# A change to a kernel

A Trainium2 kernel in raw Bass. Each change is traced through the code before it is run; then its result is given, and at the end why.

## The inputs

From the reference program:

~~~python
D_MODEL = 1024
BATCH = 1
SEQ = 128
DEPTH = 1
DEC_BATCH = 1
DEC_SEQ = 1024
PAST_LEN = 128
GRID_W = 64
N_DIR = 2
N_DN_HEADS = 8
DN_HEAD_DIM = 128
D_DN = N_DN_HEADS * DN_HEAD_DIM
D_RG = 1024
N_RG_BLOCKS = 8
RG_BLOCK = D_RG // N_RG_BLOCKS
D_MIX = D_DN + D_RG
CONV_W = 4
CONV_PAD_L = 2
CONV_PAD_R = CONV_W - 1 - CONV_PAD_L
CHUNK = 64
RG_C = 8.0
EPS = 1e-6
OFF_Z = 3 * D_DN
OFF_B = 4 * D_DN
OFF_A = OFF_B + N_DIR * N_DN_HEADS
OFF_RX = OFF_A + N_DIR * N_DN_HEADS
OFF_RG = OFF_RX + D_RG
D_IN = OFF_RG + D_RG
kernel_name = 'hybrid_deltanet_rglru_diffusion_step'
_drawn_inputs = setup_inputs
def setup_inputs(seed: int = 0) -> dict:
    key = jax.random.key(seed)
    ks = jax.random.split(key, 23)
    f32 = jnp.float32
    nrm = lambda k, shape, s: s * jax.random.normal(k, shape, f32)
    L = DEPTH
    dt = jnp.exp(jax.random.uniform(ks[14], (L, N_DIR, N_DN_HEADS), f32, math.log(1e-3), math.log(1e-1)))
    u = jax.random.uniform(ks[22], (L, N_DIR, D_RG), f32, 0.9, 0.999)
    log_sig = jnp.log(u) / RG_C
    return {
        'x_prompt': nrm(ks[0], (BATCH, SEQ, D_MODEL), 1.0),
        'x_sample': nrm(ks[1], (DEC_BATCH, DEC_SEQ, D_MODEL), 1.0),
        'state_delta': nrm(ks[2], (DEC_BATCH, L, N_DIR, N_DN_HEADS, DN_HEAD_DIM, DN_HEAD_DIM), 0.3),
        'state_rglru': nrm(ks[3], (DEC_BATCH, L, N_DIR, D_RG), 0.5),
        'c': nrm(ks[4], (DEC_BATCH, D_MODEL), 1.0),
        'c_ctx': nrm(ks[5], (D_MODEL,), 1.0),
        'ada_w': nrm(ks[6], (L, D_MODEL, 3 * D_MODEL), D_MODEL ** -0.5),
        'ada_b': nrm(ks[7], (L, 3 * D_MODEL), 0.02),
        'pre_norm_w': 1.0 + nrm(ks[8], (L, D_MODEL), 0.02),
        'post_norm_w': 1.0 + nrm(ks[9], (L, D_MODEL), 0.02),
        'w_in': nrm(ks[10], (L, D_MODEL, D_IN), D_MODEL ** -0.5),
        'w_out': nrm(ks[11], (L, D_MIX, D_MODEL), D_MIX ** -0.5),
        'dn_conv_w': nrm(ks[12], (L, CONV_W, 3 * D_DN), CONV_W ** -0.5),
        'dn_a_log': jnp.log(jax.random.uniform(ks[13], (L, N_DIR, N_DN_HEADS), f32, 1.0, 16.0)),
        'dn_dt_bias': dt + jnp.log(-jnp.expm1(-dt)),
        'dn_norm_w': 1.0 + nrm(ks[15], (L, DN_HEAD_DIM), 0.02),
        'rg_conv_w': nrm(ks[16], (L, CONV_W, D_RG), CONV_W ** -0.5),
        'rg_conv_b': nrm(ks[17], (L, D_RG), 0.01),
        'rg_w_r': nrm(ks[18], (L, N_DIR, N_RG_BLOCKS, RG_BLOCK, RG_BLOCK), RG_BLOCK ** -0.5),
        'rg_b_r': nrm(ks[19], (L, N_DIR, D_RG), 0.01),
        'rg_w_i': nrm(ks[20], (L, N_DIR, N_RG_BLOCKS, RG_BLOCK, RG_BLOCK), RG_BLOCK ** -0.5),
        'rg_b_i': nrm(ks[21], (L, N_DIR, D_RG), 0.01),
        'rg_lam': log_sig - jnp.log(-jnp.expm1(log_sig)),
    }
def setup_inputs(seed=0):
    import zlib
    import numpy as np
    out = dict(_drawn_inputs(seed))
    spreads = {}
    factors = {'state_delta': 4.599,
     'state_rglru': 5.957,
     'post_norm_w': 15.892,
     'dn_norm_w': 27.297,
     'rg_conv_b': 3.656,
     'rg_b_r': 44.057,
     'rg_b_i': 8.0}
    for name, (base, spread) in spreads.items():
        noise = np.random.default_rng([zlib.crc32(name.encode()), seed]).standard_normal(out[name].shape)
        drawn = base * np.exp(spread * noise) if base else spread * noise
        out[name] = __import__('jax').numpy.asarray(drawn.astype(out[name].dtype))
    for name, factor in factors.items():
        out[name] = (out[name] * factor).astype(out[name].dtype)
    return out
~~~

## The kernel

This version passes the check below. Parts that the changes do not touch are left out, as marked.

~~~python
import math
from contextlib import ExitStack
import numpy as np
import concourse.bass as bass
from concourse import mybir
ALU = mybir.AluOpType
ACT = mybir.ActivationFunctionType
AX = mybir.AxisListType
F32 = mybir.dt.float32
F32R = mybir.dt.float32r
P = 128
D = 1024
# ... lines 13 to 39 left out
        self.sem, self.before, self.per_head = sem, before, per_head
    def at(self, head, n):
        return head * self.per_head + (self.before + n)
# ... lines 43 to 61 left out
def hybrid_layer(nc, x_prompt, x_sample, state_delta, state_rglru, c, c_ctx, ada_w, ada_b, pre_norm_w,
# ... lines 63 to 66 left out
    with ctx:
# ... lines 68 to 94 left out
        at, off = {}, 0
# ... lines 96 to 211 left out
        w_loaded = [Count(sem("w_loaded0"), 4, 3), Count(sem("w_loaded1"), 5, 3)]
        w_hi_made = Count(sem("w_hi_made"), 9, 6)
        w_lo_made = Count(sem("w_lo_made"), 9, 6)
# ... lines 215 to 316 left out
        def _(sp):
# ... lines 318 to 334 left out
            def load_w(slot, src):
                sp.dma_start(w_raw[:, slot], src).then_inc(w_loaded[slot].sem, 16)
# ... lines 337 to 545 left out
        def _(pe):
# ... lines 547 to 592 left out
            def split_product(out, first, last, slot, k, cols):
                pe.matmul(out, w_hi[:, slot, k], hT_hi[:, k, cols], start=first, stop=False)
                pe.matmul(out, w_hi[:, slot, k], hT_lo[:, k, cols], start=False, stop=False)
                return pe.matmul(out, w_lo[:, slot, k], hT_hi[:, k, cols], start=False, stop=last)
# ... lines 597 to 610 left out
            def project_first(tile):
                pe.wait_ge(w_lo_made.sem, tile + 2)
# ... lines 613 to 619 left out
            def project(first, count, b):
                for u in range(first, first + count):
                    j, g, k = u // 24, u % 24 // 8, u % 8
                    n = u // 8
                    if u % 24 == 0:
                        pe.wait_ge(w_lo_made.sem, w_lo_made.at(b, j + 1))
                    if k == 0:
                        if n == 0:
                            pe.wait_ge(proj_taken.sem, proj_taken.prev(b, 18))
                        elif n == 1:
                            pe.wait_ge(gate_tanh.sem, gate_tanh.at(b, 12))
                        elif n == 14:
                            pe.wait_ge(gate_tanh.sem, gate_tanh.next(b, 3))
                        elif n >= 15:
                            pe.wait_ge(proj_taken.sem, proj_taken.at(b, n))
                        else:
                            pe.wait_ge(proj_taken.sem, proj_taken.at(b, n - 1))
                    o, w = GROUPS[g]
                    mm = split_product(proj_bank(n)[:, 0:w], k == 0, k == KT - 1, j % 2, k, slice(o, o + w))
                    if k == KT - 1:
                        mm.then_inc(projected.sem, 1)
            pe.wait_ge(w_lo_made.sem, 1)
            project_ba(0)
            pe.wait_ge(w_lo_made.sem, 2)
# ... lines 644 to 691 left out
            def phase_a(b, first=False):
# ... lines 693 to 699 left out
                project(48 if first else IN_SCAN, 3, b)
# ... lines 701 to 703 left out
                for f, bank in enumerate(SCORE_BANKS):
# ... lines 705 to 710 left out
                    mm.then_inc(scored.sem, 1)
                    if f == 2:
                        project(51 if first else IN_SCAN + 3, 5, b)
                if first:
                    project(56, 32, b)
                else:
                    project(IN_SCAN + 8, 80 - IN_SCAN, b)
                pe.wait_ge(silued.sem, silued.at(b, 5))
                pe.wait_ge(scores_taken.sem, scores_taken.next(b, 28))
                pe.wait_ge(turn_taken.sem, turn_taken.next(b, 12))
                turn(v_conv, (2, 3, 4))
                if not first:
                    turn_o(b)
                project(88, 24, b)
                pe.wait_ge(wg_in.sem, wg_in.next(b, 4) * 16)
                pe.wait_ge(conv_done.sem, conv_done.at(b, 3))
                for i in range(3):
                    gate(i, b)
                pe.wait_ge(turn_taken.sem, turn_taken.next(b, 21))
                turn(qT, (2, 3, 4))
                project(112, 8, b)
            def q32(d, b, first_unit, units):
                pe.wait_ge(unblocked.sem, unblocked.at(b, d + 1))
                project(first_unit, units, b - 1)
                for c in range(NCH):
                    for n in range(2):
                        k, r = 2 * n + d, 2 * n + 1 - d
                        mm = pe.matmul(banks[Q32_BANKS[d][n]][blk(r), BLK * c:BLK * c + BLK], nmat[blk(k), NCH * d + c, blk(r)],
                                       diagonals(d)[1][blk(k), NCH * d + c, :], start=True, stop=True)
                        if c == NCH - 1:
                            mm.then_inc(Q_done.sem, 1)
            def join32(d, b, first_unit, units):
                pe.wait_ge(Q_taken.sem, Q_taken.at(b, 2 * d + 2))
                project(first_unit, units, b - 1)
                for c in range(NCH):
                    for n in range(2):
                        k, r = 2 * n + d, 2 * n + 1 - d
                        bank, diagonal = banks[JOIN32_BANKS[d][n]], diagonals(d)[0][blk(r), NCH * d + c, :]
                        mm = pe.matmul(bank[blk(k), BLK * c:BLK * c + BLK], Q32[blk(r), c, :], diagonal, start=True, stop=True)
                        if n == d:
                            mm = pe.matmul(bank[blk(r), BLK * c:BLK * c + BLK], diagonal, Q32[blk(r), c, :], start=True, stop=True)
                        if c == NCH - 1:
                            mm.then_inc(dZ_done.sem, 1)
            def q64(d, b, first_unit, units):
                own, other = HALVES[d], HALVES[1 - d]
                pe.wait_ge(dZ_taken.sem, dZ_taken.at(b, 3 * d + 3))
                pe.wait_ge(Zt_placed.sem, Zt_placed.at(b, 2 * d + 2))
                project(first_unit, units, b - 1)
                for bank, (first, n) in zip(Q64_BANKS[d], PARTS):
                    for i in range(n):
                        m = NCH * d + first + i
                        mm = pe.matmul(banks[bank][other, 64 * i:64 * i + 64], nmat[own, m, other], Zt[own, m, own],
                                       start=True, stop=True)
                    mm.then_inc(Q_done.sem, 1)
            def join64(d, b, first_unit, units):
                own, other = HALVES[d], HALVES[1 - d]
                pe.wait_ge(Z_placed.sem, Z_placed.at(b, 4 * d + 4))
                pe.wait_ge(Q_taken.sem, Q_taken.at(b, 6 + 2 * d))
                project(first_unit, units, b - 1)
                for p, (bank, (first, n)) in enumerate(zip(JOIN64_BANKS[d], PARTS)):
                    for i in range(n):
                        mm = pe.matmul(banks[bank][own, 64 * i:64 * i + 64], Q64[other, first + i, :],
                                       Z[other, NCH * d + first + i, other], start=True, stop=True)
                    mm.then_inc(dZ_done.sem, 1)
            def later_gate(i, b):
                d, of_input, (o, n) = i // 6, i % 6 // 3, GROUPS[i % 3]
                pe.wait_ge(gate_tanh.sem, gate_tanh.at(b, i - 1 if i == 3 else i))
                pe.matmul(gate_bank(i)[:, 0:n], wg[:, 2 * of_input + d], xf[:, o:o + n], start=True, stop=True)\
                  .then_inc(gated.sem, 1)
# ... lines 780 to 802 stand in the diff
                def fill(count):
                    if not last:
                        project(cursor[0], count, b)
                    cursor[0] += count
                def gate_product(k, half):
                    mm = pe.matmul(banks[half][0:2, :], silu_c_late[:, :, k], adaw_gate[:, k, 512 * half:512 * half + 512],
                                   start=(k == 0), stop=(k == KT - 1))
                    if k == KT - 1:
                        mm.then_inc(gate_done, 1)
                pe.wait_ge(dZ_taken.sem, dZ_taken.at(b, 10))
                if last:
                    pe.wait_ge(gate_in, 16 * 4)
                for step in range(NCH):
                    chunk = (step, step if step == 0 else NCH - step)
                    if step:
                        for d in range(DIRS):
                            if step == 1:
                                pe.wait_ge(S_in.sem, S_in.at(b, 2) * 16)
                            else:
                                pe.wait_ge(S_made.sem, S_made.at(b, 2 * step - 2 + d + 1))
                            pe.matmul(banks[2 + d][:, 0:P], kT[:, col(chunk[d]):col(chunk[d]) + P], S[:, d],
                                      start=True, stop=True).then_inc(KS_done.sem, 1)
                        for d in range(DIRS):
                            pe.wait_ge(o_made.sem, o_made.at(b, 1 if step == 1 else 2 * step - 2 + d))
                            pe.matmul(banks[6 + d][:, 0:P], qT[:, col(chunk[d]):col(chunk[d]) + P], S[:, d],
                                      start=True, stop=True).then_inc(qS_done.sem, 1)
                        fill(1)
                        if last and step == 1:
                            pe.wait_ge(proj_taken.sem, proj_taken.prev(b, 18))
                        if last:
                            gate_product(step - 1, 0)
                    for d in range(DIRS):
                        if step:
                            pe.wait_ge(rhs_made.sem, rhs_made.at(b, 2 * step - 2 + d + 1))
                        rhs = rhs_v[:, d] if step else vtok[:, 0]
                        pe.matmul(banks[2 + d][:, P:2 * P], Z[:, d * NCH + chunk[d]], rhs, start=True, stop=True)\
                          .then_inc(solved.sem, 1)
                    fill(1)
                    if step < 2:
                        later_gate(10 + step, b)
                    if last and step == 1:
                        pe.wait_ge(gate_tanh.sem, gate_tanh.at(b, 12))
                    if last and step:
                        gate_product(step - 1, 1)
                    if step < NCH - 1:
                        for d in range(DIRS):
                            pe.wait_ge(vnew_made.sem, vnew_made.at(b, 4 * step + d + 1))
                            if step == 1 and d == 0:
                                pe.wait_ge(S_made.sem, S_made.at(b, 2))
                            pe.matmul(banks[4 + d][:, 0:P], ktok[:, chunk[d]], vd[:, d], start=True, stop=True)\
                              .then_inc(S_done.sem, 1)
                    fill(SCAN_FILLS[step] - (2 if step else 1))
                    for d in range(DIRS):
                        pe.wait_ge(vnew_made.sem, vnew_made.at(b, 4 * step + (2 if step < NCH - 1 else 0) + d + 1))
                        if step:
                            pe.wait_ge(qS_taken.sem, qS_taken.at(b, 2 * step - 2 + d + 1))
                        pe.matmul(banks[6 + d if step else 6][:, P:2 * P], decay[:, d * NCH + chunk[d]], vt[:, d],
                                  start=(step > 0 or d == 0), stop=(step > 0 or d == 1)).then_inc(stepped.sem, 1)
            phase_a(-1, first=True)
            for h in range(HEADS - 1):
                joins(h)
                scan(h)
                phase_a(h)
            joins(HEADS - 1, last=True)
            scan(HEADS - 1, last=True)
            turn_o(HEADS - 1)
            pe.wait_ge(oz_made.sem, oz_made.at(HEADS - 1, 4))
            pe.wait_ge(rg_scanned.sem, rg_scanned.at(HEADS - 1, 6))
            pe.transpose(banks[7][0:16, 0:P], hc[:, 244:260], ident).then_inc(states_turned, 1)
# ... lines 872 to 894 left out
        def _(act):
# ... lines 896 to 915 left out
            def high_w(slot, loaded):
                act.wait_ge(w_loaded[slot].sem, loaded)
                act.activation(w_hi[:, slot], w_raw[:, slot], ACT.Copy).then_inc(w_hi_made.sem, 1)
            high_w(1, 16)
# ... lines 920 to 938 left out
            for g in range(len(GROUPS)):
# ... lines 940 to 943 left out
                if g == 0:
                    high_w(0, 16)
# ... lines 946 to 951 left out
            def take_projection(n, b):
                j, g = n // 3, n % 3
                o, w = GROUPS[g]
                act.wait_ge(projected.sem, projected.at(b, n + 1))
                if j < 4:
                    if g == 0:
                        act.wait_ge(conv_done.sem, conv_done.at(b, j + 1))
                    act.activation(raw[:, j % 2, 2 + o:2 + o + w], proj_bank(n)[:, 0:w], ACT.Copy).then_inc(proj_taken.sem, 1)
                else:
                    if g == 0 and j == 4:
                        act.wait_ge(oz_made.sem, oz_made.at(b, 4))
                    elif g == 0:
                        act.wait_ge(rg_out_made.sem, rg_out_made.at(b, 2))
                    act.activation((sz, sg)[j - 4][:, o:o + w], proj_bank(n)[:, 0:w], ACT.Copy).then_inc(proj_taken.sem, 1)
# ... lines 966 to 968 left out
            high_w(1, 32)
# ... lines 970 to 976 left out
            high_w(0, 32)
# ... lines 978 to 985 left out
            high_w(1, 48)
# ... lines 987 to 991 left out
            high_w(0, 48)
# ... lines 993 to 1000 left out
                d, of_input, (o, n) = i // 6, i % 6 // 3, GROUPS[i % 3]
                to, bias = (RC, bi_h) if of_input else (late_rate if d else RA, br_h)
                act.wait_ge(gated.sem, gated.at(b, i + 1))
                act.activation(to[:, o:o + n], gate_bank(i)[:, 0:n], ACT.Tanh, scale=0.5, bias=bias[:, d:d + 1])\
                   .then_inc(gate_tanh.sem, 1)
            def gain_root(d, b):
                act.wait_ge(rg_u_made.sem, rg_u_made.at(b, d + 1))
                act.activation(RB, RB, ACT.Sqrt, scale=0.25).then_inc(rg_root.sem, 1)
            def exp_decay(m, b):
                if m == 0:
                    act.wait_ge(head_cols_made.sem, head_cols_made.next(b, 1))
                if m % NCH == 0:
                    act.wait_ge(masked.sem, masked.next(b, m // NCH + 1))
                act.activation(Zt[:, m], Zt[:, m], ACT.Exp, bias=hcv["ncum"][:, m // NCH, m % NCH:m % NCH + 1])\
                   .then_inc(decay_exped.sem, 1)
            def phase_a(b, first=False):
                for n in range(3):
                    act.wait_ge(turned.sem, turned.next(b, n + 1))
                    ps = banks[2 + n]
                    act.activation(ktok[:, 3 * n:3 * n + 3], ps[:, 0:3 * P].rearrange("p (c d) -> p c d", d=P),
                                   ACT.Copy).then_inc(turn_taken.sem, 1)
                    for i in range(3):
                        c1 = 3 * n + i
                        act.activation(k_squares[:, P * c1:P * c1 + P], ps[:, P * i:P * i + P], ACT.Square,
                                       accum_out=hcc["ssk"][:, c1:c1 + 1]).then_inc(turn_taken.sem, 1)
                if first:
                    for m in range(INST):
                        exp_decay(m, b)
                else:
                    take_projection(4, b)
                    act.wait_ge(o_made.sem, o_made.at(b, 17))
                    act.wait_ge(rg_out_made.sem, rg_out_made.at(b, 1))
                    square_o(b)
                act.wait_ge(ss_done.sem, ss_done.next(b, 1))
                act.activation(hcc["rkinv"], hcc["ssk"], ACT.Sqrt).then_inc(rk_root.sem, 1)
                if not first:
                    take_projection(5, b)
                act.wait_ge(proj_taken.sem, proj_taken.at(b, 6))
                act.wait_ge(rg_out_made.sem, rg_out_made.at(b, 1))
                act.activation(v_conv, raw[:, 1, 0:TW], ACT.Copy, scale=convw[:, 0, bd(b + 17, 1)]).then_inc(v_begun.sem, 1)
                take_projection(6, b)
                act.wait_ge(scores_taken.sem, scores_taken.next(b, 28))
                for q in range(4):
                    act.activation(block_in[blk(q), 0:NCH, :], nmat[blk(q), 0:NCH, blk(q)], ACT.Copy).then_inc(block_copied.sem, 1)
                if not first:
                    act.wait_ge(o_meaned.sem, o_meaned.at(b, 1))
                    act.activation(hcc["rstd"], hcc["rstd"], ACT.Sqrt).then_inc(o_rooted.sem, 1)
                high_w(1, (w_loaded[1].at(b, 2) if not first else 4) * 16)
                take_projection(7, b)
                act.wait_ge(conv_done.sem, conv_done.at(b, 4))
                act.activation(v_conv, v_conv, ACT.Silu, scale=2.0).then_inc(silued.sem, 1)
                take_projection(8, b)
                high_w(0, w_loaded[0].at(b, 3) * 16)
                for n in (9, 10):
                    take_projection(n, b)
                act.wait_ge(rk_root.sem, rk_root.next(b, 1))
                for n in range(3):
                    act.wait_ge(turned.sem, turned.next(b, 3 + n + 1))
                    for i in range(3):
                        c1 = 3 * n + i
                        act.activation(vtok[:, c1], banks[2 + n][:, P * i:P * i + P], ACT.Copy,
                                       scale=hcc["rkinv"][:, c1:c1 + 1]).then_inc(turn_taken.sem, 1)
                take_projection(11, b)
                high_w(1, w_loaded[1].at(b, 3) * 16)
                for n in (12, 13):
                    take_projection(n, b)
                act.wait_ge(head_cols_made.sem, head_cols_made.next(b, 4))
                if not first:
                    act.wait_ge(o_turned.sem, o_turned.at(b, 3))
# ... lines 1070 to 1075 stand in the diff
                    act.wait_ge(turned.sem, turned.next(b, 6 + n + 1))
                    for i in range(3):
# ... lines 1078 to 1084 stand in the diff
                act.activation(RC, RA, ACT.Square).then_inc(rg_t_made.sem, 1)
            def joins(b, last=False):
                def place_Zt(d):
                    act.wait_ge(unblocked.sem, unblocked.at(b, d + 1))
                    m = head_part(d)
                    for q in (2 * d, 2 * d + 1):
                        act.activation(Zt[blk(q), m, blk(q)], diagonals(d)[1][blk(q), m, :], ACT.Copy).then_inc(Zt_placed.sem, 1)
                def take_join32(d):
                    m = head_part(d)
                    for n in range(2):
                        k, r, bank = 2 * n + d, 2 * n + 1 - d, banks[JOIN32_BANKS[d][n]]
                        act.wait_ge(dZ_done.sem, dZ_done.at(b, 2 * d + n + 1))
                        act.activation(Z[blk(k), m, blk(r)], bank[blk(k), 0:NCH * BLK].rearrange("p (c i) -> p c i", i=BLK),
                                       ACT.Copy).then_inc(dZ_taken.sem, 1)
                        if n == d:
                            act.activation(Zt[blk(r), m, blk(k)], bank[blk(r), 0:NCH * BLK].rearrange("p (c i) -> p c i", i=BLK),
                                           ACT.Copy).then_inc(dZ_taken.sem, 1)
                def take_join64(d):
                    own, other = HALVES[d], HALVES[1 - d]
                    for p, (bank, (first, n)) in enumerate(zip(JOIN64_BANKS[d], PARTS)):
                        act.wait_ge(dZ_done.sem, dZ_done.at(b, 5 + 2 * d + p))
                        act.activation(Z[own, head_part(d, first, n), other],
                                       banks[bank][own, 0:64 * n].rearrange("p (c i) -> p c i", i=64), ACT.Copy).then_inc(dZ_taken.sem, 1)
                act.wait_ge(Zt_cleared.sem, Zt_cleared.at(b, 1))
                place_Zt(0)
                place_Zt(1)
# ... lines 1111 to 1119 stand in the diff
                take_gate(7, b)
# ... lines 1121 to 1137 stand in the diff
                for step in range(NCH):
                    chunk = (step, step if step == 0 else NCH - step)
                    for to, scale in ((vd, "Pdec"), (vt, "Pk")):
                        if to is vd and step == NCH - 1:
                            continue
                        for d in range(DIRS):
                            act.wait_ge(solved.sem, solved.at(b, 2 * step + d + 1))
                            c1 = slice(chunk[d], chunk[d] + 1)
                            act.activation(to[:, d], banks[2 + d][:, P:2 * P], ACT.Copy, scale=hcv[scale][:, d, c1])\
                               .then_inc(vnew_made.sem, 1)
                    if step == 0:
                        act.wait_ge(rg_u_made.sem, rg_u_made.at(b, 2))
                        take_gate(9, b)
                        take_gate(10, b)
                    if step == 1:
                        take_gate(11, b)
                    if not last:
                        for m in range(DECAYS_TO[step], DECAYS_TO[step + 1]):
                            exp_decay(m, b)
                    if step == 2 and not last:
                        high_w(1, w_loaded[1].at(b, 1) * 16)
                    if step == 4:
                        gain_root(1, b)
                    done[1] += SCAN_FILLS[step]
                    while 8 * (done[0] + 1) <= done[1]:
                        if not last and done[0] < 4:
                            take_projection(done[0], b)
                        done[0] += 1
                    if step in (5, 6):
                        x = (sz, sg)[step - 5]
                        act.activation(x, x, ACT.Silu).then_inc(silued.sem, 1)
                if not last:
                    act.wait_ge(conv_done.sem, conv_done.at(b, 1))
                    act.wait_ge(KS_done.sem, KS_done.at(b, 16))
                    act.activation(kT, k_conv, ACT.Silu, scale=2.0).then_inc(silued.sem, 1)
                    high_w(0, w_loaded[0].at(b, 2) * 16)
                    act.wait_ge(conv_done.sem, conv_done.at(b, 2))
                    act.wait_ge(qS_done.sem, qS_done.at(b, 16))
                    act.activation(qT, q_conv, ACT.Silu, scale=2.0).then_inc(silued.sem, 1)
                else:
                    act.wait_ge(o_made.sem, o_made.at(b, 17))
                    act.wait_ge(rg_out_made.sem, rg_out_made.at(b, 1))
                    square_o(b)
            def first_gate(i, b):
                o, n = GROUPS[i]
                act.wait_ge(gated.sem, gated.next(b, i + 1))
                act.activation(RA[:, o:o + n], banks[i % 2][:, 0:n], ACT.Tanh, scale=0.5, bias=br_h[:, 0:1])\
                   .then_inc(gate_tanh.sem, 1)
            def first_decay(b):
                act.wait_ge(gate_tanh.sem, gate_tanh.next(b, 3))
                act.activation(RB, RA, ACT.Tanh, scale=nc8_h[:, 0:1], bias=nc8_h[:, 0:1]).then_inc(rg_t_made.sem, 1)
                act.wait_ge(rg_t_made.sem, rg_t_made.next(b, 1))
                act.activation(RA, RA, ACT.Exp, scale=c8_h[:, 0:1], bias=c8_h[:, 0:1]).then_inc(rg_t_made.sem, 1)
            phase_a(-1, first=True)
            with act.Fori(0, HEADS - 1) as h:
                joins(h)
                scan(h)
                phase_a(h)
            joins(HEADS - 1, last=True)
            scan(HEADS - 1, last=True)
            act.wait_ge(o_meaned.sem, o_meaned.at(HEADS - 1, 1))
            act.activation(hcc["rstd"], hcc["rstd"], ACT.Sqrt).then_inc(o_rooted.sem, 1)
            def high_part(buf, n, loaded):
                act.wait_ge(ot_in[buf], loaded)
                if not isinstance(n, int) or n >= 2:
                    act.wait_ge(y_done, n - 1)
                act.activation(ot_hi[:, buf], ot[:, buf], ACT.Copy).then_inc(ot_hi_made, 1)
            def y_tile(buf, n):
                act.wait_ge(y_done, n + 1)
# ... lines 1207 to 1232 left out
        def _(dve):
# ... lines 1234 to 1269 left out
            def low_w(slot, made):
                dve.wait_ge(w_hi_made.sem, made)
                dve.tensor_tensor(w_lo[:, slot], w_raw[:, slot], w_hi[:, slot].bitcast(F32), ALU.subtract)\
                   .then_inc(w_lo_made.sem, 1)
            low_w(1, 1)
# ... lines 1275 to 1298 left out
            for g in range(len(GROUPS)):
# ... lines 1300 to 1305 left out
                if g == 0:
                    low_w(0, 2)
# ... lines 1308 to 1318 left out
            low_w(1, 3)
# ... lines 1320 to 1355 left out
            low_w(0, 4)
# ... lines 1357 to 1371 left out
            low_w(1, 5)
# ... lines 1373 to 1376 left out
            low_w(0, 6)
# ... lines 1378 to 1427 left out
            def phase_a(b, first=False):
                if not first:
                    conv(2, xf, b + 1, 2)
                    low_w(0, w_lo_made.at(b, 3))
# ... lines 1432 to 1449 left out
                            dve.wait_ge(decay_exped.sem, decay_exped.next(b, m + 1))
                            dve.scalar_tensor_tensor(nmat[:, m], ps[:, i, 0], neg_Pk[:, d, 2 * f + i:2 * f + i + 1],
                                                     Zt[:, m], ALU.mult, ALU.mult).then_inc(scores_taken.sem, 1)
                    for d in range(DIRS):
                        dve.tensor_tensor(dview[:, d, cs], ps[:, :, 1], Zt_rows[:, d, cs], ALU.mult).then_inc(scores_taken.sem, 1)
                dve.wait_ge(scores_taken.sem, scores_taken.next(b, 28))
                for q in range(4):
                    r = slice(BLK * q, BLK * q + BLK)
                    own.later(dve.transpose(block_in[r, NCH:INST, :], nmat[r, NCH:INST, r]))
                if not first:
                    mean_o(b)
                dve.wait_ge(v_begun.sem, v_begun.next(b, 1))
                for t in range(1, 4):
                    conv(3, v_conv, b + 1, t)
                low_w(1, w_lo_made.at(b, 4))
                if not first:
                    norm_o(b)
                dve.wait_ge(block_copied.sem, block_copied.next(b, 4))
                own.settle()
                own(dve.transpose(sub[1].rearrange("p (c r) -> p c r", c=BLK), sub[0].rearrange("p (m c) -> p c m", c=BLK)))
                own(dve.memset(sub[1][:, 0:SQ:BLK + 1], 1.0))
                for k in range(1, BLK - 1):
                    if k == 4:
                        low_w(0, w_lo_made.at(b, 5))
                    if k == 10 and not first:
                        rg_piece("gate", 0, b)
                    if k == 17:
                        low_w(1, w_lo_made.at(b, 6))
                    if k == 14 and not first:
                        gate_o(b)
                    rows = BLK - 1 - k
                    tmp = view("sub_tmp", 0, rows * k).rearrange("p (a b) -> p a b", b=k)
                    own(dve.scalar_tensor_tensor(tmp, X[:, k + 1:, k:k + 1].to_broadcast([P, rows, k]), 1.0,
                                                 X[:, k:k + 1, 0:k].to_broadcast([P, rows, k]), ALU.mult, ALU.mult))
                    own(dve.scalar_tensor_tensor(X[:, k + 1:, 0:k], X[:, k + 1:, 0:k], 1.0, tmp, ALU.mult, ALU.add))
                if not first:
                    dve.wait_ge(prompt_S_stored.sem, prompt_S_stored.at(b, 1) * 16)
                dve.transpose(sub[0].rearrange("p (m b) -> p b m", b=BLK), X.rearrange("p a b -> p b a"))\
                   .then_inc(unblocked.sem, 1)
                dve.transpose(sub[2].rearrange("p (m a) -> p a m", a=BLK), X).then_inc(unblocked.sem, 1)
            def joins(b, last=False):
                def place_Z(d):
                    m = head_part(d)
                    for q in range(4):
                        dve.tensor_copy(Z[blk(q), m, blk(q)], diagonals(d)[0][blk(q), m, :]).then_inc(Z_placed.sem, 1)
                def take_q32(d):
                    for n in range(2):
                        r = 2 * n + 1 - d
                        dve.wait_ge(Q_done.sem, Q_done.at(b, 2 * d + n + 1))
                        dve.tensor_copy(Q32[blk(r), :, :], banks[Q32_BANKS[d][n]][blk(r), 0:NCH * BLK].rearrange("p (c i) -> p c i", i=BLK))\
                           .then_inc(Q_taken.sem, 1)
                def take_q64(d):
                    other = HALVES[1 - d]
                    for p, (bank, (first, n)) in enumerate(zip(Q64_BANKS[d], PARTS)):
                        dve.wait_ge(Q_done.sem, Q_done.at(b, 5 + 2 * d + p))
                        dve.tensor_copy(Q64[other, first:first + n, :],
                                        banks[bank][other, 0:64 * n].rearrange("p (c i) -> p c i", i=64)).then_inc(Q_taken.sem, 1)
                dve.wait_ge(unblocked.sem, unblocked.at(b, 2))
                rg_piece("u", 0, b)
                take_q32(0)
                take_q32(1)
                place_Z(0)
                place_Z(1)
                take_q64(0)
                rg_piece("ix", 0, b)
                take_q64(1)
                rg_piece("bx", 0, b)
                rg_piece("scan", 0, b)
# ... lines 1518 to 1529 stand in the diff
            def scan(b, last=False):
                def background(step):
                    if step == 2:
                        rg_piece("ix", 1, b)
                    if step == 5:
                        rg_piece("bx", 1, b)
                    if step == 6:
                        rg_piece("scan", 1, b)
                        dve.wait_ge(rg_scanned.sem, rg_scanned.at(b, 6))
                    if step == 7:
                        rg_piece("sum", 0, b)
                    if not last:
                        if step == 3:
                            low_w(1, w_lo_made.at(b, 2))
                        for j, t in TAPS[step]:
                            if t == 0 and j == 1:
                                dve.wait_ge(proj_taken.sem, proj_taken.prev(b, 12))
                            elif t == 0:
                                dve.wait_ge(proj_taken.sem, proj_taken.at(b, 3))
                            conv(j, (k_conv, q_conv, xf)[j], b + 1, t)
                    if step == NCH - 1 and last:
                        rg_piece("gate", 0, b)
                dve.wait_ge(head_cols_made.sem, head_cols_made.at(b, 4))
                for step in range(NCH):
                    chunk = (step, step if step == 0 else NCH - step)
                    if step:
                        for d in range(DIRS):
                            dve.wait_ge(KS_done.sem, KS_done.at(b, 2 * step - 2 + d + 1))
                            c1 = slice(chunk[d], chunk[d] + 1)
                            dve.scalar_tensor_tensor(rhs_v[:, d], banks[2 + d][:, 0:P], hcv["negeG"][:, d, c1],
                                                     vtok[:, chunk[d]], ALU.mult, ALU.add).then_inc(rhs_made.sem, 1)
                        for d in range(DIRS):
                            ch, c1 = chunk[d], slice(chunk[d], chunk[d] + 1)
                            dve.wait_ge(qS_done.sem, qS_done.at(b, 2 * step - 2 + d + 1))
                            if step <= 4:
                                dve.tensor_scalar(o_tok[:, ch], banks[6 + d][:, 0:P], hcv["negeG"][:, d, c1], None,
                                                  ALU.mult).then_inc(qS_taken.sem, 1)
                            else:
                                if d == 0:
                                    dve.wait_ge(o_made.sem, o_made.at(b, 2 * step - 1))
                                dve.scalar_tensor_tensor(o_tok[:, ch], banks[6 + d][:, 0:P], hcv["negeG"][:, d, c1],
                                                         o_tok[:, ch], ALU.mult, ALU.add).then_inc(qS_taken.sem, 1)
                    if step < NCH - 1:
                        background(step)
                    if step == 0:
                        for d in range(DIRS):
                            dve.wait_ge(S_done.sem, S_done.at(b, d + 1))
                            dve.tensor_copy(S_new[:, d], banks[4 + d][:, 0:P]).then_inc(S_made.sem, 1)
                        dve.wait_ge(stepped.sem, stepped.at(b, 2))
                        dve.tensor_scalar(o_tok[:, 0], banks[6][:, P:2 * P], -1.0, None, ALU.mult).then_inc(o_made.sem, 1)
                        continue
                    if step < NCH - 1:
                        for d in range(DIRS):
                            dve.wait_ge(S_done.sem, S_done.at(b, 2 * step + d + 1))
                            if step == 1:
                                dve.wait_ge(S_in.sem, S_in.at(b, 2) * 16)
                            else:
                                dve.wait_ge(S_made.sem, S_made.at(b, 2 * step - 2 + d + 1))
                            ch = chunk[d]
                            dve.scalar_tensor_tensor(S[:, d], S[:, d], hcv["gl"][:, d, ch:ch + 1], banks[4 + d][:, 0:P],
                                                     ALU.mult, ALU.add).then_inc(S_made.sem, 1)
                    for d in range(DIRS):
                        ch = chunk[d]
                        dve.wait_ge(stepped.sem, stepped.at(b, 2 * step + d + 1))
                        if d == 0:
                            dve.wait_ge(qS_taken.sem, qS_taken.at(b, 2 * step))
                        dve.tensor_tensor(o_tok[:, ch], o_tok[:, ch], banks[6 + d][:, P:2 * P], ALU.subtract)\
                           .then_inc(o_made.sem, 1)
# ... lines 1598 to 1606 left out
            joins(HEADS - 1, last=True)
            scan(HEADS - 1, last=True)
# ... lines 1609 to 1693 left out
~~~

## The check

Each version is built for the chip and then run in the instruction-level simulator with its race detector on. The run must end, and the outputs must be finite and agree with the reference within bounds. A version can fail by a data race, a semaphore race, a deadlock, NaN or inf, wrong values, a read of memory that it has not written, or a refusal by the build. The simulator fills memory that was never written with NaN and refuses most reads of bytes that still belong to an earlier tile.

## Change 1, to the kernel above

~~~diff
--- before.py
+++ after.py
@@ -780,23 +780,23 @@
             def joins(b, last=False):
                 pe.wait_ge(turn_taken.sem, turn_taken.at(b, 30))
                 pe.wait_ge(oz_made.sem, oz_made.prev(b, 4))
-                q32(0, b, 120, 2)
-                q32(1, b, 122, 1)
+                project(120, 4, b - 1)
+                q32(0, b, 124, 1)
+                q32(1, b, 125, 1)
                 later_gate(3, b)
-                join32(0, b, 123, 2)
-                join32(1, b, 125, 1)
+                join32(0, b, 126, 2)
+                join32(1, b, 128, 1)
                 later_gate(4, b)
-                project(126, 2, b - 1)
+                project(129, 2, b - 1)
                 later_gate(5, b)
-                q64(0, b, 128, 2)
+                q64(0, b, 131, 2)
                 later_gate(6, b)
-                q64(1, b, 130, 1)
-                join64(0, b, 131, 2)
+                q64(1, b, 133, 1)
+                join64(0, b, 134, 2)
                 later_gate(7, b)
-                join64(1, b, 133, 1)
+                join64(1, b, 136, 1)
                 later_gate(8, b)
-                project(134, 6, b - 1)
-                project(140, 4, b - 1)
+                project(137, 7, b - 1)
                 later_gate(9, b)
             def scan(b, last=False):
                 cursor = [0]
@@ -1070,6 +1070,7 @@
                 for i in range(3):
                     first_gate(i, b)
                 first_decay(b)
+                take_projection(14, b)
                 if not first:
                     act.wait_ge(rg_stored.sem, rg_stored.at(b, 2) * 16)
                 for n in range(3):
@@ -1078,7 +1079,6 @@
                         c1 = 3 * n + i
                         act.activation(q_squares[:, P * c1:P * c1 + P], banks[2 + n][:, P * i:P * i + P], ACT.Square,
                                        accum_out=hcc["ssq"][:, c1:c1 + 1]).then_inc(turn_taken.sem, 1)
-                take_projection(14, b)
                 if not first:
                     act.wait_ge(oz_stored.sem, oz_stored.at(b, 1) * 16)
                 act.wait_ge(rg_t_made.sem, rg_t_made.next(b, 2))
@@ -1111,9 +1111,9 @@
                 gain_root(0, b)
                 take_gate(3, b)
                 take_join32(0)
+                take_projection(15, b - 1)
+                take_join32(1)
                 take_gate(4, b)
-                take_join32(1)
-                take_projection(15, b - 1)
                 take_gate(5, b)
                 act.wait_ge(Z_placed.sem, Z_placed.at(b, 8))
                 take_gate(6, b)
@@ -1121,17 +1121,17 @@
                 take_join64(0)
                 take_gate(8, b)
                 take_join64(1)
-                if not last:
-                    high_w(0, w_loaded[0].at(b, 1) * 16)
                 take_projection(16, b - 1)
                 act.wait_ge(rg_scanned.sem, rg_scanned.at(b, 2))
                 act.wait_ge(gate_tanh.sem, gate_tanh.at(b, 9))
                 act.activation(RB, late_rate, ACT.Tanh, scale=nc8_h[:, 1:2], bias=nc8_h[:, 1:2]).then_inc(rg_t_made.sem, 1)
-                take_projection(17, b - 1)
                 act.wait_ge(rg_t_made.sem, rg_t_made.at(b, 4))
                 act.activation(late_rate, late_rate, ACT.Exp, scale=c8_h[:, 1:2], bias=c8_h[:, 1:2]).then_inc(rg_t_made.sem, 1)
                 act.wait_ge(rg_t_made.sem, rg_t_made.at(b, 5))
                 act.activation(RC, late_rate, ACT.Square).then_inc(rg_t_made.sem, 1)
+                if not last:
+                    high_w(0, w_loaded[0].at(b, 1) * 16)
+                take_projection(17, b - 1)
             DECAYS_TO = (0, 4, 9, 12, 18, 18, 18, 18, 18, 18)
             def scan(b, last=False):
                 done = [0, 0]
@@ -1518,12 +1518,12 @@
                 dve.wait_ge(turn_taken.sem, turn_taken.at(b, 30))
                 dve.tensor_scalar(hcc["epsq"], hcc["ssq"], P * EPS, P * EPS * EPS, ALU.mult, ALU.add).then_inc(ss_done.sem, 1)
                 if not last:
-                    low_w(0, w_lo_made.at(b, 1))
                     dve.wait_ge(proj_taken.sem, proj_taken.prev(b, 9))
                     conv(0, k_conv, b + 1, 0)
                     conv(0, k_conv, b + 1, 1)
                 rg_piece("u", 1, b)
                 if not last:
+                    low_w(0, w_lo_made.at(b, 1))
                     conv(0, k_conv, b + 1, 2)
                     conv(0, k_conv, b + 1, 3)
             TAPS = [[], [(1, 0)], [(1, 1)], [(1, 2)], [(1, 3)], [], [], [(2, 0)], [(2, 1)]]
~~~

### Trace

1. The hunks, in order.
 - PE `joins`: `project(120, 4, b - 1)` now stands before `q32(0)`, and all later unit numbers shift up. `join32(1)` takes unit 128, `join64(0)` takes 134 and 135, `join64(1)` takes 136, and the closing call is `project(137, 7, b - 1)`. It touches `proj_bank(n)`, `projected` and the `proj_taken` waits.
 - ACT `phase_a`: `take_projection(14, b)` moves ahead of the q squares.
 - ACT `joins`: `take_projection(15, b - 1)` and `take_join32(1)` go ahead of `take_gate(4, b)`.
 - ACT `joins`: `high_w(0, ...)` and `take_projection(17, b - 1)` go behind the late rate activations.
 - DVE `joins`: `low_w(0, ...)` goes behind `rg_piece("u", 1, b)`.

2. Coverage of units. The new calls cover 120-123, 124, 125, 126-127, 128, 129-130, 131-132, 133, 134-135, 136 and 137-143. Every unit from 120 to 143 appears once, in order. Group n = u // 8 begins at 120 (n=15), 128 (n=16) and 136 (n=17), and ends at 127, 135 and 143. Nothing is skipped, so each group's `projected` increment still occurs once.

3. Meaning of the wait at a group's start. For `n >= 15` the code has `pe.wait_ge(proj_taken.sem, proj_taken.at(b, n))`. Each `take_projection(n)` adds one. ACT itself does `act.wait_ge(proj_taken.sem, proj_taken.at(b, 6))` just after take 5, so `at(b, m)` is satisfied by takes 0 to m-1. Therefore unit 120 needs take 14, unit 128 needs take 15, and unit 136 needs take 16.

4. Take 14, moved earlier. Does it wait on something PE issues only after the q squares are taken? It waits for `projected.at(b, 15)`. PE supplies that in `project(112, 8, b)`, behind `turn(qT, (2, 3, 4))`. Unit 112 (n=14) waits for `gate_tanh.next(b, 3)`, which the three `first_gate` calls supply before the moved line. The wait before the turn is `turn_taken.next(b, 21)`, which the vtok copies reach (12 + 9). The q squares are counts 22 to 30 and are not needed there. The printed lines close this. The body of `turn` is left out.
 The destination is `sz` with g=2 and j=4. The `oz_made` wait belongs to g=0 in take 12, which comes earlier on the same engine, so it still precedes the write.

5. Start of `joins`, head 0, b-1 = -1. PE waits for `turn_taken.at(0, 30)`, then unit 120 needs take 14, which is done in `phase_a`. `q32(0)` waits for `unblocked` 1 and `q32(1)` for 2. DVE supplies both without needing anything from this PE stretch. `later_gate(3)` waits for `gate_tanh` 2, which the first gates provide.

6. Take 15. PE `join32(0)` waits for `Q_taken` 2, projects 126 and 127 (so `projected` reaches `at(-1, 16)`), then issues the dZ matmuls. ACT runs `take_gate(3)`, then `take_join32(0)` on `dZ_done` 1 and 2, then take 15 on `projected` 16. PE `join32(1)` reaches unit 128 and waits for take 15. Is there a cycle? ACT has what it needs from work issued before unit 128, so take 15 runs. PE then issues `join32(1)`, ACT takes it, and `later_gate(4)` and `take_gate(4)` pair up. This stretch closes, and the moved take is exactly what lets unit 128 sit inside `join32(1)`.

7. Middle stretch. Units 129 and 130 have no group start. `later_gate(5)` waits for `gate_tanh` 5, supplied by `take_gate(4)`. `q64(0)` needs `dZ_taken` 3: `take_join32(0)` gives two increments plus one for n == d, which is 3. Its projects are 131 and 132. `later_gate(6)` needs `take_gate(5)`, which follows directly. ACT then waits for `Z_placed` 8, a DVE step behind the two `take_q32` calls, both satisfied. `q64(1)` needs `dZ_taken` 6, which is met. `join64(0)` needs `Z_placed` 4 and `Q_taken` 6. It projects 134 and 135, which finishes n=16 and sets `projected` to `at(-1, 17)`, and then issues its matmuls. `later_gate(7)` needs `gate_tanh` 7 from `take_gate(6)`. No cycle so far.

8. `join64(1, b, 136, 1)`. After `Z_placed` 8 and `Q_taken` 8 it calls `project(136, 1, -1)`. Here u % 8 = 0 and n = 17, so PE waits for `proj_taken.at(-1, 17)`, that is, take 16. Can ACT reach take 16 at this moment? ACT's order is `take_gate(7, b)`, `take_join64(0)`, `take_gate(8, b)`, `take_join64(1)`, `take_projection(16, b - 1)`. `take_gate(7)` and `take_join64(0)` are served by PE work already issued. `take_gate(8)` executes `act.wait_ge(gated.sem, gated.at(b, i + 1))`, which is `gated` 9. The ninth increment comes from `later_gate(8, b)`, which in PE order stands after `join64(1, ...)`. PE sits at unit 136 in front of it.

9. Could something else free either side? `proj_taken` stands at 16 of the 17 required for head -1, as takes 0 to 15 are done. The next increment is take 16, behind `take_gate(8)` on the same in-order ACT stream. Nor would passing `take_gate(8)` be enough: `take_join64(1)` waits for `dZ_done` 7 + p, which `join64(1)` issues only after its `project` call. So two separate edges close the cycle. Before the change `join64(1)` projected unit 133, with no group start, and unit 136 came only after `later_gate(8)`, so the wait was harmless.

10. The remaining moves. `high_w(0)` writes `w_hi` slot 0, while units 120-143 have j=5 and read slot 1, so no conflict arises with them. `low_w(0)` behind `rg_piece("u", 1, b)` waits for `w_hi_made`, which ACT gives after its RC square. PE's use of it is in `scan`, guarded by `w_lo_made.at(b, 1)`. Take 17 waits for unit 143, which stands before `later_gate(9)` and depends on none of the late rate activations. These would be sound if reached.

11. Weighing. The Trainium skill states that ScalarE's queue is strict FIFO and that matmuls start and complete in program order, so neither engine can step past its blocked wait. The cycle of step 8 uses plain counts and holds on every schedule, first at head 0, before any value could be compared. No race was found ahead of it. The forecast is a hang in the first `joins`, with PE waiting for `proj_taken` 17 and ACT for `gated` 9.

Verdict before the run: it deadlocks (chance of passing: 2 in 100).

### Result

The version deadlocked.

~~~text
DeadlockException: Deadlock detected!
simulate(): machine quiescent with 44 timeline(s) still parked — deadlock:
  core 0 I-10206: parked on SemWait { wait: SyncWait { sync_type: semaphore, id: 190, ant_name: Some("rg_t_made"), wait_mode: sem_ge_reg, wait_value: None, wait_reg: Some("DVE_tmp_10203") }, receive_overhead_ns: 7 }
  core 0 I-11310: parked on SemWait { wait: SyncWait { sync_type: semaphore, id: 174, ant_name: Some("projected"), wait_mode: sem_ge_reg, wait_value: None, wait_reg: Some("SP_tmp_154") }, receive_overhead_ns: 0 }
  core 0 I-11333: parked on SemWait { wait: SyncWait { sync_type: semaphore, id: 217, ant_name: Some("S_made"), wait_mode: sem_ge_reg, wait_value: None, wait_reg: Some("Pool_tmp_447") }, receive_overhead_ns: 8 }
  core 0 I-1637: parked on SemWait { wait: SyncWait { sync_type: semaphore, id: 175, ant_name: Some("proj_taken"), wait_mode: sem_ge_imm, wait_value: Some(23), wait_reg: None }, receive_overhead_ns: 29 }
[cut]
~~~

## Trying a fix

Step 8 found it. PE's park at `proj_taken` 23 fits `proj_taken.at(-1, 17)` at unit 136, likely with offset 24. The ACT and `gated` entries likely fall in the cut; DVE's `rg_t_made` park follows. Take 16 must precede `take_gate(8, b)`, leaving the new projection schedule whole.

~~~diff
--- before.py
+++ after.py
@@ -1120,7 +1120,7 @@
                 take_gate(7, b)
                 take_join64(0)
+                take_projection(16, b - 1)
                 take_gate(8, b)
                 take_join64(1)
-                take_projection(16, b - 1)
                 act.wait_ge(rg_scanned.sem, rg_scanned.at(b, 2))
                 act.wait_ge(gate_tanh.sem, gate_tanh.at(b, 9))
~~~

Take 16 needs only `projected.at(b - 1, 17)`, which unit 135 supplies in `join64(0)`. It then releases unit 136, `join64(1)` and `later_gate(8)`, which serve the next two ACT calls. No count changes, and the `sg` guard stays in take 15. The remaining risk is a left-out bank or loader dependency, perhaps behind the later `high_w(0)`, or a fault that appears only from head 1 onward. The printed waits close, so passing is likely. Chance of passing: 88 in 100.

The patched version passed the check.

The pass confirms that take 16 ahead of `take_gate(8, b)` cures the deadlock, and that no later head hid a second fault; it was not run on a chip. No line of the change is given up, and group 16 ends in `join64(0)`, before `later_gate(7)`, so no new cross-engine wait arises. The offset 24, a guess at a left-out line, stays unproven, as does each hunk alone. ACT's park is not in the printed messages and is read from the code alone. No printed DVE line waits for `rg_t_made`, so the link from that park to the cycle is inferred.

## Why change 1 failed

The rule is the code's in-order waits: a take that frees a bank may not stand behind results that PE issues after the wait for that take. The Trainium skill's page on debugging hangs names unsatisfiable waits as a cause, so a chip would hang too (not run). In the starting kernel unit 136 lay in `project(134, 6, b - 1)`, after `later_gate(8, b)`, which made the late take harmless.

The trace in hindsight. The forecast was right. Step 8 decided it, by setting unit 136's wait for take 16 against `take_gate(8, b)`. Step 9 added the `dZ_done` edge.

Step 4 rested on the left-out body of `turn`. Steps 6 to 8 took DVE's progress for granted, although the body of `rg_piece`, which DVE calls before `take_q32(0)` and again between `take_q64(0)` and `take_q64(1)`, is left out. The patched version keeps the moved take 14, take 15, `high_w` and `low_w` and passes, which settles those doubts for the simulator and bears out steps 6 and 10.

To carry over. When work units are renumbered across helper calls, find which call now holds each group's first unit, and check that the consumer's release of the bank it waits for does not sit behind results the producer issues after that point.
